# Eviction-completion semaphores of a hand-synchronised MoE feed-forward kernel: separate counters per evicting engine and a shared wait helper

A Trainium2 kernel in Tile, reviewed for correctness before it was run.

## The reference

~~~python
import numpy as np
def setup_inputs():
    n_experts, capacity, hidden, expert_hidden = 8, 256, 512, 2048
    return {
        "x": np.random.randn(n_experts, capacity, hidden).astype(np.float32),
        "w1": np.random.randn(n_experts, hidden, expert_hidden).astype(np.float32),
        "w2": np.random.randn(n_experts, expert_hidden, hidden).astype(np.float32),
        "b1": np.random.randn(n_experts, expert_hidden).astype(np.float32),
        "b2": np.random.randn(n_experts, hidden).astype(np.float32),
    }
def reference(x: np.ndarray, w1: np.ndarray, w2: np.ndarray,
              b1: np.ndarray, b2: np.ndarray) -> np.ndarray:
    h = np.matmul(x, w1) + b1[:, np.newaxis, :]
    h = np.maximum(h, 0)
    return (np.matmul(h, w2) + b2[:, np.newaxis, :]).astype(np.float32)
import numpy as _np_drawn
_drawn = setup_inputs
def setup_inputs():
    _np_drawn.random.seed(5911908)
    return _drawn()
~~~

## The kernel before

This version failed with a semaphore race:

~~~text
SemaphoreRace: Activation (I-505) increments semaphore 106:out1 from 5 to 6 and is not ordered after SP (I-564)'s wait for it >= 5, which can be met by DVE (I-215) (incremented it to 5) and also by this update: on hardware the wait may pass after either.
~~~

~~~python
from contextlib import ExitStack
import concourse.bass as bass
import concourse.tile as tile
from concourse import bass_utils, mybir
from concourse._compat import with_exitstack
@with_exitstack
def kernel_body(
    ctx: ExitStack,
    tc: tile.TileContext,
    x: bass.AP,
    w1: bass.AP,
    w2: bass.AP,
    b1: bass.AP,
    b2: bass.AP,
    out: bass.AP,
):
    nc = tc.nc
    fp32 = mybir.dt.float32
    fp16 = mybir.dt.float16
    relu = mybir.ActivationFunctionType.Relu
    PE = mybir.EngineType.PE
    E, T, H = x.shape
    M = w1.shape[2]
    P = 128
    nTB = T // P
    nKC = H // P
    nJ = M // P
    half = nJ // 2
    FIRST = 12
    B = 32
    nB = P // B
    LAG = 3
    NW = 3
    NPH = 4
    GROUPS = {0: 4, 4: 2}
    HALVED = (E - 2, E - 1)
    X_LOADS = {2: 4, 6: 2}
    group_of = {first + i: (first, n) for first, n in GROUPS.items() for i in range(n)}
    def sbuf(name, shape, dtype):
        return ctx.enter_context(nc.sbuf_tensor(name, shape, dtype))
    def sem(name):
        return ctx.enter_context(nc.semaphore(name=name))
    ones1 = sbuf("ones1", [1, P], fp16)
    warm = sbuf("warm", [1, P], fp16)
    b2_sb = sbuf("b2_sb", [1, (LAG + E) * H], fp16)
    b1_rows = sbuf("b1_rows", [E * nB, M // nB], fp32)
    b1T = sbuf("b1T", [P, nJ * B + nB - 1], fp32)
    w1_sb = sbuf("w1_sb", [P, NW * nKC * M], fp16)
    w2_sb = sbuf("w2_sb", [P, NW * nJ * H], fp16)
    xT = sbuf("xT", [P, 2 * nKC * T], fp16)
    hT = sbuf("hT", [P, (LAG + 1) * nJ * T], fp16)
    x32 = [sbuf(f"x32_{e}", [P, nTB, H], fp32) for e in range(2)]
    x16 = {}
    for e in range(2):
        x16[e] = (sbuf(f"x_{e}", [P, nTB, H], fp16), 0, nTB)
    x_group = {}
    for first, n in X_LOADS.items():
        R = n * T // P
        x_group[first] = sbuf(f"x_{first}", [P, R, H], fp16)
        for i in range(n):
            x16[first + i] = (x_group[first], i * (P // n), R)
    results = {}
    for first, n in GROUPS.items():
        t = sbuf(f"out_{first}", [P, n * nTB, H], fp32)
        for i in range(n):
            results[first + i] = t
    results[E - 2], results[E - 1] = x32
    ph = ctx.enter_context(nc.psum_tensor("ph", [P, NPH, H], fp32))
    po = ctx.enter_context(nc.psum_tensor("po", [P, 2 * nTB * H], fp32))
    landed = {}
    def load(engine, key, **kw):
        landed[key] = sem(f"d_{key}")
        engine.dma_start(**kw).then_inc(landed[key], 16)
    s_b1 = sem("b1T")
    s_xT = sem("xT")
    s_ph = sem("ph")
    s_credit = sem("ph_free")
    s_po = sem("po")
    s_out = [sem(f"out{tb}") for tb in range(nTB)]
    s_go = sem("weights")
    s_last = sem("last_stores")
    nc.vector.sem_inc(s_last, 16 * len(HALVED))
    def rows_of(e):
        return x16[e][2] // nTB, group_of.get(e, (e, 1))[1]
    def by_row(e):
        n, m = rows_of(e)
        return n == 1 or m == 1 or n == m
    def columns(e, ap):
        n, m = rows_of(e)
        if by_row(e) and n == m:
            return ap.rearrange("p (k tb i) -> p tb k i", tb=nTB, k=m)
        if by_row(e) and n > 1:
            return ap.rearrange("p (n tb i) -> p tb i n", tb=nTB, n=n)
        return ap.rearrange("p (tb i k) -> p tb k i", tb=nTB, k=m)
    def transposes(e):
        t, p0, R = x16[e]
        n = R // nTB
        if e >= 2:
            first = max(f for f in X_LOADS if f <= e)
            nc.vector.wait_ge(landed[f"x{first}"], 16)
            nc.vector.wait_ge(s_ph, nJ * (e - 1))
        mine = xT[:, e % 2 * nKC * T : (e % 2 + 1) * nKC * T].rearrange("p (kc t) -> p kc t", kc=nKC)
        last = None
        for g in range(T // R // B):
            src = t[p0 + B * g : p0 + B * (g + 1)]
            for b in range(nB):
                block = src[:, :, b * (H // nB) : (b + 1) * (H // nB)]
                dst = mine[b * B : (b + 1) * B]
                if by_row(e):
                    last = nc.vector.transpose(
                        out=dst.rearrange("p kc (r g i) -> p g kc r i", r=R, i=B)[:, g],
                        in_=block.rearrange("p r (i kc) -> p kc r i", kc=nKC))
                    continue
                for tb in range(nTB):
                    last = nc.vector.transpose(
                        out=dst.rearrange("p kc (tb g i n) -> p tb g kc n i", tb=nTB, i=B, n=n)[:, tb, g],
                        in_=block.rearrange("p (n tb) (i kc) -> p tb kc n i", tb=nTB, kc=nKC)[:, tb])
        return last
    nc.vector.memset(ones1[:], 1.0)
    tc.keep_in_program_order(nc.scalar.activation(out=warm[:], in_=ones1[:], func=relu))
    tc.keep_in_program_order(nc.scalar.dma_start(
        out=b1_rows[:], in_=b1.rearrange("e (b i) -> (e b) i", b=nB)))
    for e in range(2):
        nc.sync.dma_start(out=x32[e][:], in_=x[e].rearrange("(p tb) h -> p tb h", tb=nTB))
    nc.vector.tensor_copy(out=x16[0][0][:], in_=x32[0][:])
    transposes(0)
    tc.keep_in_program_order(nc.scalar.copy(out=x16[1][0][:], in_=x32[1][:]))
    section = ctx.enter_context(ExitStack())
    by_hand = section.enter_context(tc.tile_critical(
        sync_engine=mybir.EngineType.SP, no_gpsimd_drain=True))
    def load_x(first):
        n = X_LOADS[first]
        R = n * T // P
        load(nc.gpsimd, f"x{first}", out=x_group[first][:],
             in_=x[first : first + n].rearrange("e (p r) h -> (e p) r h", r=R))
    def load_w1(e):
        if e >= NW:
            nc.gpsimd.wait_ge(s_ph, nJ * (e - NW + 1))
        at = e % NW * nKC * M
        load(nc.gpsimd, f"w1_{e}",
             out=w1_sb[:, at : at + nKC * M].rearrange("p (kc m) -> p kc m", kc=nKC),
             in_=w1[e].rearrange("(p kc) m -> p kc m", kc=nKC))
    def load_w2(e):
        if e >= NW:
            nc.gpsimd.wait_ge(s_po, nTB * (e - NW + 1))
        dst = w2_sb[:, e % NW * nJ * H : (e % NW + 1) * nJ * H].rearrange("p (j h) -> p j h", j=nJ)
        src = w2[e].rearrange("(p j) h -> p j h", j=nJ)
        cuts = (0, FIRST, nJ) if e in HALVED else (0, nJ)
        for lo, hi in zip(cuts, cuts[1:]):
            load(nc.gpsimd, f"w2_{e}_{lo}", out=dst[:, lo:hi], in_=src[:, lo:hi])
    def flush(first):
        n = GROUPS[first]
        for tb in range(nTB):
            nc.gpsimd.wait_ge(s_out[tb], first + n)
        load(nc.gpsimd, f"out{first}", in_=results[first][:],
             out=out[first : first + n].rearrange("e (p r) h -> (e p) r h", r=n * nTB))
    load_w1(0)
    load(nc.gpsimd, "b2", out=b2_sb[:, LAG * H :],
         in_=b2.rearrange("e h -> (e h)").rearrange("(o f) -> o f", o=1))
    for s in range(1, E + LAG - 1):
        if s < E:
            if s in X_LOADS:
                load_x(s)
            load_w1(s)
        if s >= LAG:
            load_w2(s - LAG)
    load_w2(E - 1)
    tc.wait_critical_data_deps()
    for first in GROUPS:
        flush(first)
    nc.vector.sem_inc(s_last, -16 * len(HALVED))
    nc.vector.sem_inc(s_xT, 1)
    for b in range(nB):
        turned = nc.vector.transpose(
            out=b1T[b * B : (b + 1) * B, nB - 1 - b : nB - 1 - b + nJ * B],
            in_=b1_rows[:].rearrange("r (i j) -> r j i", j=nJ),
        )
    turned.then_inc(s_b1, 1)
    def evict(e, tb):
        by_vector = tb == 1 and e < E - LAG
        engine = nc.vector if by_vector else nc.scalar
        copy = nc.vector.tensor_copy if by_vector else nc.scalar.copy
        first, n = group_of.get(e, (e, 1))
        rows = P // n
        at = (e - first) * rows
        engine.wait_ge(s_po, nTB * e + tb + 1)
        for k in range(n):
            bank = (e % 2 * nTB + tb) * H
            last = copy(out=results[e][at : at + rows, k * nTB + tb, :],
                        in_=po[k * rows : (k + 1) * rows, bank : bank + H])
        last.then_inc(s_out[tb], 1)
    for s in range(E):
        if s + 1 < E:
            transposes(s + 1).then_inc(s_xT, 1)
        if s >= LAG:
            evict(s - LAG, 1)
    nc.scalar.wait_ge(s_b1, 1)
    for s in range(E + LAG):
        if s < E:
            if s > LAG:
                nc.scalar.wait_ge(s_po, nTB * (s - LAG))
            for j in range(nJ):
                mine = hT[:, s % (LAG + 1) * nJ * T : (s % (LAG + 1) + 1) * nJ * T]
                bias_at = j * B + s * nB + nB - 1
                nc.scalar.wait_ge(s_ph, nJ * s + j + 1)
                view = columns(s, ph[:, j % NPH, 0:T])
                nc.scalar.activation(
                    out=mine.rearrange("p (tb j k i) -> p j tb k i", tb=nTB, j=nJ, k=view.shape[2])[:, j],
                    in_=view,
                    func=relu,
                    bias=b1T[:, bias_at : bias_at + 1],
                    scale=1.0,
                ).then_inc(s_credit, 1)
        if s >= LAG:
            evict(s - LAG, 0)
        if s >= E:
            evict(s - LAG, 1)
    for first in GROUPS:
        nc.scalar.wait_ge(landed[f"out{first}"], 16)
    def go(key, n=1):
        nc.sync.wait_ge(landed[key], 16)
        nc.sync.sem_inc(s_go, n)
    def store(e, p0, p1, engine):
        dst = out[e].rearrange("(p r) h -> p r h", r=nTB)
        engine.dma_start(out=dst[p0:p1], in_=results[e][p0:p1]).then_inc(s_last, 16)
    for s in range(E + LAG):
        if s == 0:
            nc.sync.wait_ge(landed["b2"], 16)
        if s < E:
            nc.sync.wait_ge(s_xT, s + 1)
            go(f"w1_{s}")
        e = s - LAG
        if e >= 2:
            for tb in range(nTB):
                nc.sync.wait_ge(s_out[tb], e - 1)
        if e >= 0 and e not in HALVED:
            go(f"w2_{e}_0", 2 * nTB)
        elif e == E - 2:
            go(f"w2_{e}_0")
            go(f"w2_{e}_{FIRST}", 2 * nTB - 1)
        elif e == E - 1:
            go(f"w2_{e}_0")
            for tb in range(nTB):
                nc.sync.wait_ge(s_out[tb], e)
            store(E - 2, 0, P, nc.sync)
            go(f"w2_{e}_{FIRST}", 2 * nTB - 1)
    for tb in range(nTB):
        nc.sync.wait_ge(s_out[tb], E)
    store(E - 1, 0, P, nc.sync)
    nc.tensor.sem_inc(s_credit, NPH)
    def take(s, n=1):
        nc.tensor.wait_ge(s, n).then_inc(s, -n)
    def at(value, most):
        return nc.tensor.snap(value.with_bounds(min_val=0, max_val=most))
    with nc.Fori(0, E + LAG, 1, engines=[PE]) as s:
        nc.tensor.wait_ge(s_credit, NPH)
        w_at = at(s % NW * (nKC * M), (NW - 1) * nKC * M)
        with nc.tensor.If(s < E):
            x_at = at(s % 2 * (nKC * T), nKC * T)
            take(s_go)
            with nc.Fori(w_at, w_at + nJ, half, engines=[PE]) as w_from:
                w_from = w_from.with_bounds(min_val=0, max_val=(NW - 1) * nKC * M + half)
                for j in range(half):
                    for kc in range(nKC):
                        last = nc.tensor.matmul(
                            ph[:, j % NPH, 0:T],
                            w1_sb[:, bass.ds(w_from + (kc * M + j), P, nJ)],
                            xT[:, bass.ds(x_at + kc * T, T)],
                            start=(kc == 0),
                            stop=(kc == nKC - 1),
                        )
                        if kc == 0:
                            last.wait_op(s_credit, j + 1, "sem-ge")
                    last.then_inc(s_ph, 1)
                nc.tensor.sem_inc(s_credit, -half)
        with nc.tensor.If(s >= LAG):
            t_at = at((s + 1) % (LAG + 1) * (nTB * H), LAG * nTB * H)
            with nc.Fori(t_at, t_at + nTB * H, H, engines=[PE]) as t:
                t = t.with_bounds(min_val=0, max_val=((LAG + 1) * nTB - 1) * H)
                nc.tensor.wait_ge(s_go, 1)
                bank = po[:, bass.ds((t % (2 * nTB * H)).with_bounds(min_val=0, max_val=(2 * nTB - 1) * H), H)]
                nc.tensor.matmul(bank, ones1[:], b2_sb[:, bass.ds(s * H, H)],
                                 start=True, stop=False)
                for j in range(nJ):
                    if j == FIRST:
                        nc.tensor.wait_ge(s_go, 2)
                    last = nc.tensor.matmul(
                        bank,
                        hT[:, bass.ds(t * (nJ * P // H) + j * P, P)],
                        w2_sb[:, bass.ds(w_at + j * H, H)],
                        start=False,
                        stop=(j == nJ - 1),
                    )
                last.then_inc(s_po, 1)
                nc.tensor.sem_inc(s_go, -2)
    section.close()
    landing = nc.sync.nop().wait_op(s_last, 16 * len(HALVED), "sem-ge")
    tc.add_manual_dep(landing.ins, by_hand.name, mybir.DependencyInfo(
        mybir.DependencyClass.NoSync, mybir.DependencyReason.DATA), reason="behind the section")
_INS = ['x', 'w1', 'w2', 'b1', 'b2']
_OUTS = [((8, 256, 512), 'float32')]
def kernel(**inputs):
    import numpy as _np
    import concourse.bacc as _bacc
    import concourse.tile as _tile
    from concourse import mybir as _mybir
    from concourse.bass_utils import run_bass_kernel_spmd as _run
    nc = _bacc.Bacc("TRN2", target_bir_lowering=False, num_devices=1)
    arrays, args = {}, []
    for name in _INS:
        a = _np.ascontiguousarray(inputs[name])
        if a.dtype.kind in "iu":
            a = a.astype(_np.int64)
        arrays[f"in_{name}_dram"] = a
        args.append(nc.dram_tensor(f"in_{name}_dram", a.shape, _mybir.dt.from_np(a.dtype), kind="ExternalInput").ap())
    for i, (shape, dtype) in enumerate(_OUTS):
        dt = _mybir.dt.from_np(_np.dtype(dtype))
        args.append(nc.dram_tensor(f"out_{i}_dram", shape, dt, kind="ExternalOutput").ap())
    with _tile.TileContext(nc) as tc:
        kernel_body(tc, *args)
    r = _run(nc, [arrays], core_ids=[0])
    got = tuple(r.results[0][f"out_{i}_dram"] for i in range(len(_OUTS)))
    return got[0]
~~~

## The change

The second token block is evicted from PSUM by the Vector engine for the first five experts and by the Scalar engine for the last three. Both engines used to count on `s_out[1]`, so a wait on that count could be met by either. The change gives the Scalar engine's late evictions their own semaphore, `s_tail`. All waits for "the first n experts are evicted" now go through one helper, `wait_out`, which picks the semaphores and counts for n.

~~~diff
--- before.py
+++ after.py
@@ -75,8 +75,9 @@
     s_xT = sem("xT")
     s_ph = sem("ph")
     s_credit = sem("ph_free")
     s_po = sem("po")
+    s_tail = sem("out_tail")
     s_out = [sem(f"out{tb}") for tb in range(nTB)]
     s_go = sem("weights")
     s_last = sem("last_stores")
     nc.vector.sem_inc(s_last, 16 * len(HALVED))
@@ -127,8 +128,28 @@
     tc.keep_in_program_order(nc.scalar.copy(out=x16[1][0][:], in_=x32[1][:]))
     section = ctx.enter_context(ExitStack())
     by_hand = section.enter_context(tc.tile_critical(
         sync_engine=mybir.EngineType.SP, no_gpsimd_drain=True))
+    def evict(e, tb):
+        by_vector = tb == 1 and e < E - LAG
+        engine = nc.vector if by_vector else nc.scalar
+        copy = nc.vector.tensor_copy if by_vector else nc.scalar.copy
+        first, n = group_of.get(e, (e, 1))
+        rows = P // n
+        at = (e - first) * rows
+        engine.wait_ge(s_po, nTB * e + tb + 1)
+        for k in range(n):
+            bank = (e % 2 * nTB + tb) * H
+            last = copy(out=results[e][at : at + rows, k * nTB + tb, :],
+                        in_=po[k * rows : (k + 1) * rows, bank : bank + H])
+        last.then_inc(s_tail if tb and not by_vector else s_out[tb], 1)
+    def wait_out(engine, n):
+        for tb in range(nTB):
+            if n <= E - LAG:
+                engine.wait_ge(s_out[tb], n)
+        if n > E - LAG:
+            engine.wait_ge(s_out[1], E - LAG)
+            engine.wait_ge(s_tail, n - (E - LAG))
     def load_x(first):
         n = X_LOADS[first]
         R = n * T // P
         load(nc.gpsimd, f"x{first}", out=x_group[first][:],
@@ -149,10 +170,9 @@
         for lo, hi in zip(cuts, cuts[1:]):
             load(nc.gpsimd, f"w2_{e}_{lo}", out=dst[:, lo:hi], in_=src[:, lo:hi])
     def flush(first):
         n = GROUPS[first]
-        for tb in range(nTB):
-            nc.gpsimd.wait_ge(s_out[tb], first + n)
+        wait_out(nc.gpsimd, first + n)
         load(nc.gpsimd, f"out{first}", in_=results[first][:],
              out=out[first : first + n].rearrange("e (p r) h -> (e p) r h", r=n * nTB))
     load_w1(0)
     load(nc.gpsimd, "b2", out=b2_sb[:, LAG * H :],
@@ -175,21 +195,8 @@
             out=b1T[b * B : (b + 1) * B, nB - 1 - b : nB - 1 - b + nJ * B],
             in_=b1_rows[:].rearrange("r (i j) -> r j i", j=nJ),
         )
     turned.then_inc(s_b1, 1)
-    def evict(e, tb):
-        by_vector = tb == 1 and e < E - LAG
-        engine = nc.vector if by_vector else nc.scalar
-        copy = nc.vector.tensor_copy if by_vector else nc.scalar.copy
-        first, n = group_of.get(e, (e, 1))
-        rows = P // n
-        at = (e - first) * rows
-        engine.wait_ge(s_po, nTB * e + tb + 1)
-        for k in range(n):
-            bank = (e % 2 * nTB + tb) * H
-            last = copy(out=results[e][at : at + rows, k * nTB + tb, :],
-                        in_=po[k * rows : (k + 1) * rows, bank : bank + H])
-        last.then_inc(s_out[tb], 1)
     for s in range(E):
         if s + 1 < E:
             transposes(s + 1).then_inc(s_xT, 1)
         if s >= LAG:
@@ -230,23 +237,20 @@
             nc.sync.wait_ge(s_xT, s + 1)
             go(f"w1_{s}")
         e = s - LAG
         if e >= 2:
-            for tb in range(nTB):
-                nc.sync.wait_ge(s_out[tb], e - 1)
+            wait_out(nc.sync, e - 1)
         if e >= 0 and e not in HALVED:
             go(f"w2_{e}_0", 2 * nTB)
         elif e == E - 2:
             go(f"w2_{e}_0")
             go(f"w2_{e}_{FIRST}", 2 * nTB - 1)
         elif e == E - 1:
             go(f"w2_{e}_0")
-            for tb in range(nTB):
-                nc.sync.wait_ge(s_out[tb], e)
+            wait_out(nc.sync, e)
             store(E - 2, 0, P, nc.sync)
             go(f"w2_{e}_{FIRST}", 2 * nTB - 1)
-    for tb in range(nTB):
-        nc.sync.wait_ge(s_out[tb], E)
+    wait_out(nc.sync, E)
     store(E - 1, 0, P, nc.sync)
     nc.tensor.sem_inc(s_credit, NPH)
     def take(s, n=1):
         nc.tensor.wait_ge(s, n).then_inc(s, -n)
~~~

## The check

The check is the build for the chip, then a run in the instruction-level simulator with its race detector on. The run must end, and the outputs must be finite and agree with the reference within bounds. The ways it can end:

A. it passes
B. a data race: two accesses to the same memory (SBUF, PSUM or DRAM) that nothing orders, a PSUM bank conflict among them
C. a semaphore race: a wait that different increments can meet, or an increment or clear that is not ordered with a wait and can change what the wait sees
D. deadlock or hang: instructions wait on each other for ever, whether the build finds the cycle, the simulator stops, or the run times out
E. NaN or inf turns up in an output or on the way
F. wrong values: finite, but they differ from the reference by more than the check allows
G. a read of memory that was never written or still holds another tile's data, or an access out of bounds
H. the build refuses the kernel: no space, an operand or instruction that the hardware rules do not allow, or a check of the builder such as low-precision accumulation
I. the chip stops the program with an error

## The review, before the run

Constants: E=8, LAG=3, nTB=2, nJ=16, NPH=4, so E-LAG=5.

**Who increments what.**
- `evict(e, 1)` runs on Vector for e=0..4, giving `s_out[1]` five increments, all from Vector.
- It runs on Scalar for e=5,6,7, giving `s_tail` three increments, all from Scalar.
- `evict(e, 0)` always runs on Scalar, so `s_out[0]` ends at 8.
- Each of the three now has one incrementing engine. The reported pair, Vector to 5 and Scalar to 6 on one counter, is gone.

**Waits against counts.**
- SP calls `wait_out(nc.sync, e - 1)` for e=2..7, so n=1..6.
- n=1..5 waits for n on both `s_out` semaphores. n=6 waits for `s_out[1]`>=5 and `s_tail`>=1.
- n=7, before `store(E - 2, ...)`, needs `s_tail`>=2. n=8, before the last store, needs 3. Three increments exist.
- GpSimd's `flush(0)` uses n=4, and `flush(4)` uses n=6. Every count is reachable.

**Least trusted place.** For n>5, `wait_out` does not wait on `s_out[0]` at all.
- It relies on Scalar's order. For s>=E the loop calls `evict(s - LAG, 0)` and then `evict(s - LAG, 1)` on the same engine. The Trainium skill's TensorE page describes ScalarE as strict FIFO.
- `s_tail`>=k therefore implies that `evict(4+k, 0)` and everything before it on Scalar has finished.
- The kernel already uses this form: in a grouped eviction only the last of two or four copies carries the increment.
- Expert 4's Vector eviction is covered separately by `s_out[1]`>=5.

**PSUM `po`.**
- Expert e writes banks `e % 2 * nTB + tb`. Expert 6 reuses expert 4's banks after n=5, where both semaphores are waited on.
- Expert 7 reuses expert 5's banks after `s_tail`>=1, which covers both Scalar reads.
- `ph` has four banks guarded by `s_credit`. Four credits, plus one per activation, less 8 per half, never go below zero.

**`s_go`.**
- SP adds 1 per w1 and 4 per w2, split 1+3 for the halved experts. PE takes 1, then 2 per token block.
- SP adds in the order PE consumes. At expert 7, 1 lets PE start and `wait_ge(s_go, 2)` holds it at j=12 until the second piece.

**Deadlock.**
- SP's `wait_out(nc.sync, 7)` sits between the two `go` calls of expert 7. It needs expert 6 evicted, hence `s_po`>=14.
- PE finishes expert 6 without further credit, so there is no cycle.
- `flush(4)` follows all loads on GpSimd. Scalar waits for the flushes only after its last eviction.

**`s_last`.** Vector's -32 precedes `sem_inc(s_xT, 1)`, on which SP waits before any store. The landing wait for 32 therefore needs both 16-count stores. This code is unchanged, but it runs after the point where the old version stopped.

**Buffer reuse.**
- w1 and w2 slots wait on `s_ph` and `s_po` three experts back, hT four back, xT two back.
- `x32` becomes the result buffer of experts 6 and 7, long after its casts.

**Layouts.**
- Experts 0-1: output row k*32+i is token 8i+2k+tb. Experts 2-3 give the same through `(k tb i)`.
- Experts 4-5 give 4i+2k+tb, and experts 6-7 give 2p+tb. All match the flush and store views.
- The b1 column `j*32+4s+3` matches the shifted transposes. The b2 offset `s*H` equals `(LAG+e)*H`.

**Build and numerics.**
- `evict` moved earlier as a definition, and every name it uses already exists. One more semaphore brings the explicit set to about 43, under the 256 on the core, of which some are reserved.
- fp16 operands with fp32 accumulation are unchanged, and hidden values around 22 are far from overflow.

The remaining doubt is the last two trips and the landing wait, which the old run may not have reached.

Chances: A 84%, B 4%, C 5%, D 2%, E 0.5%, F 2%, G 1%, H 1%, I 0.5%.

Forecast: A

## The result

The version passed the check.

## Why

The earlier run shows the fault that this change had to remove. On `out1`, SP's wait for 5 could be met by DVE's fifth increment. Activation's sixth increment was not ordered after that wait, so it could meet the wait too.

**One incrementer per counter.** The fix is `last.then_inc(s_tail if tb and not by_vector else s_out[tb], 1)`. `by_vector` is true for `tb == 1` and experts 0 to 4, so `s_out[1]` gets five increments, all from Vector, and stops at 5. Experts 5, 6 and 7 give `s_tail` three, all from Scalar. `s_out[0]` gets eight, all from Scalar. A wait for 5 on `s_out[1]` now has only Vector's fifth increment to meet it. Had the tail kept counting on `s_out[1]`, the printed race would have stayed.

**Counts in `wait_out`.** SP asks for n = 1 to 6 from the `e >= 2` branch, then 7 and 8 before the two stores. GpSimd asks for 4 and 6. For n of 6, 7 and 8 the waits are `s_out[1]` at 5 and `s_tail` at 1, 2 and 3, all reachable. Counting `s_tail` by plain `n` would have asked for 6, 7 and 8 of a counter that ends at 3, and SP would have hung.

**Token block 0 in the tail.** For n above 5 nothing waits on `s_out[0]`. Code order on Scalar covers it, provided Scalar also finishes its copies in that order: in trips with `s >= E`, `evict(s - LAG, 0)` comes before `evict(s - LAG, 1)`. `s_tail` at k therefore stands for both blocks of expert 4 + k. Swapping those two calls would let the store of an expert, or the matmuls of the expert two later, start while block 0 was still being copied. The passing run accepts this ordering.

**The boundary.** `if n <= E - LAG` matters at n = 5, where SP guards expert 6's reuse of expert 4's banks. With `<` there and `>=` in the second test, n = 5 would wait for `s_out[1]` at 5 and `s_tail` at 0. Nothing would then wait for Scalar's eviction of expert 4's block 0, and PE could overwrite a bank still being read. This variant was not run.

**Last trips.** Between expert 7's two `go` calls SP waits for expert 6's evictions. All four `s_go` counts for expert 6 have been sent by then, so PE can finish it and no cycle forms. The landing wait for 32 cannot be met by the initial 32: Vector's `-16 * len(HALVED)` precedes `nc.vector.sem_inc(s_xT, 1)`, and SP waits on `s_xT` before any store.

**What the evidence does not settle.** The earlier message names one pair. The pass covers the whole kernel at once, so it does not show separately that each ordering above is necessary. No run with a part left out is shown.

## On a chip

The Trainium skill's PSUM page says that an increment on a sequencer-only instruction is not a completion signal. `nc.vector.sem_inc(s_xT, 1)` after `transposes(0)` therefore depends on what the section entry and `tc.wait_critical_data_deps()` before it wait for; the printed code shows the call but not the waits it makes. The VectorE page also warns of a trn2 deadlock under dense completion increments from several engines; no chip run is shown that would test either point.

## The review in hindsight

The forecast was right. The deciding step was to list the incrementing engine of each counter ("Each of the three now has one incrementing engine") and then to test the one place where the new helper waits on less than before. The review saw that n above 5 skips `s_out[0]` and closed the gap with the order of the two `evict` calls in the tail.

There are two small flaws. First, "strict FIFO" speaks of the queue, while "has finished" needs completion in order. The review went from one to the other without an extra line. The PSUM page's statement that engine-attached updates fire on completion covers only the instruction that carries the update.

Second, "about 43" semaphores is a miscount. The code makes 10 named ones and 23 through `load`: 8 for w1, 10 for w2, 2 for x, 1 for b2 and 2 for the flushes. That is 33, and the conclusion stands against the 256 on the core, of which some are reserved.

## What to carry to other kernels

When two engines take turns at one kind of work, list for every semaphore which engine makes each increment, then check whether a wait at the hand-over value can also be met by the other engine's next increment. Giving each engine its own counter removes that ambiguity, but every wait must then be recounted on both sides of the hand-over, the boundary value included. Where a wait on one counter stands for work that another counter used to cover, find the program order on the incrementing engine that this rests on, and check that the work also completes in that order; DMAs issued from one engine, for example, need not.
